# Rework of constant loading, generator pacing and the delta-rule block-inverse transpose in the hybrid layer kernel

A Trainium2 kernel in Tile, reviewed for correctness before it was run.

## The reference

~~~python
import math
import jax, jax.numpy as jnp
from jax import lax
import numpy as np
D_MODEL = 2048
BATCH = 1
SEQ = 512
DEPTH = 1
N_DN_HEADS = 6
DN_HEAD_DIM = 128
DN_WIDTH = N_DN_HEADS * DN_HEAD_DIM
DN_QKV_WIDTH = 3 * DN_WIDTH
DN_CONV = 4
DN_CHUNK = 64
DT_MIN = 0.001
DT_MAX = 0.1
N_SWA_HEADS = 6
N_SWA_KV = 2
SWA_HEAD_DIM = 128
SWA_WIDTH = N_SWA_HEADS * SWA_HEAD_DIM
SWA_KV_WIDTH = N_SWA_KV * SWA_HEAD_DIM
WINDOW = 128
SWA_BLOCK = 128
MEM_LEN = 256
N_MEM_HEADS = 4
MEM_HEAD_DIM = 128
MEM_WIDTH = N_MEM_HEADS * MEM_HEAD_DIM
N_BUCKETS = 32
MAX_DISTANCE = 128
N_BRANCHES = 3
D_FF = 4 * D_MODEL
EPS = 1e-6
IN_SIZES = [DN_QKV_WIDTH, DN_WIDTH, N_DN_HEADS, N_DN_HEADS,
            SWA_WIDTH, SWA_KV_WIDTH, SWA_KV_WIDTH, MEM_WIDTH, N_BRANCHES * D_MODEL]
IN_WIDTH = sum(IN_SIZES)
IN_SPLITS = [int(v) for v in np.cumsum(IN_SIZES[:-1])]
kernel_name = "hybrid_gdn_swa_memxattn_layer"
def rms_norm(x, w, eps=EPS):
    xf = x.astype(jnp.float32)
    y = xf * lax.rsqrt(jnp.mean(xf * xf, axis=-1, keepdims=True) + eps)
    return (y * w.astype(jnp.float32)).astype(x.dtype)
def l2_norm(x, eps=EPS):
    xf = x.astype(jnp.float32)
    return xf * lax.rsqrt(jnp.sum(xf * xf, axis=-1, keepdims=True) + eps)
def causal_depthwise_conv(x, w):
    k = w.shape[0]
    return lax.conv_general_dilated(
        x, w[:, None, :].astype(x.dtype), window_strides=(1,), padding=[(k - 1, 0)],
        dimension_numbers=("NWC", "WIO", "NWC"), feature_group_count=x.shape[-1])
def t5_bucket(dist):
    n = jnp.maximum(dist, 0)
    max_exact = N_BUCKETS // 2
    nf = jnp.maximum(n, 1).astype(jnp.float32)
    large = max_exact + (jnp.log(nf / max_exact) / math.log(MAX_DISTANCE / max_exact)
                         * (N_BUCKETS - max_exact)).astype(jnp.int32)
    large = jnp.minimum(large, N_BUCKETS - 1)
    return jnp.where(n < max_exact, n, large)
def gated_delta_rule(q, k, v, beta, g):
    B, S, H, DK = q.shape
    DV = v.shape[-1]
    C = DN_CHUNK
    NC = S // C
    def chunks(t):
        return t.reshape(B, NC, C, H, -1).transpose(0, 3, 1, 2, 4)
    q, k, v = chunks(q), chunks(k), chunks(v)
    beta = beta.reshape(B, NC, C, H).transpose(0, 3, 1, 2)
    G = jnp.cumsum(g.reshape(B, NC, C, H).transpose(0, 3, 1, 2), axis=-1)
    idx = jnp.arange(C)
    strict = idx[:, None] > idx[None, :]
    incl = idx[:, None] >= idx[None, :]
    dG = G[..., :, None] - G[..., None, :]
    decay_strict = jnp.exp(jnp.where(strict, dG, -jnp.inf))
    decay_incl = jnp.exp(jnp.where(incl, dG, -jnp.inf))
    kk = jnp.einsum("bhnid,bhnjd->bhnij", k, k)
    a_mat = jnp.eye(C, dtype=jnp.float32) + beta[..., None] * kk * decay_strict
    rhs = jnp.concatenate([v * beta[..., None], k * (beta * jnp.exp(G))[..., None]], axis=-1)
    sol = lax.linalg.triangular_solve(a_mat, rhs, left_side=True, lower=True, unit_diagonal=True)
    u, w = sol[..., :DV], sol[..., DV:]
    p = jnp.einsum("bhnid,bhnjd->bhnij", q, k) * decay_incl
    qg = q * jnp.exp(G)[..., None]
    kd = k * jnp.exp(G[..., -1:] - G)[..., None]
    gc = jnp.exp(G[..., -1])
    xs = (jnp.moveaxis(u, 2, 0), jnp.moveaxis(w, 2, 0), jnp.moveaxis(p, 2, 0),
          jnp.moveaxis(qg, 2, 0), jnp.moveaxis(kd, 2, 0), jnp.moveaxis(gc, 2, 0))
    def step(state, inp):
        u_c, w_c, p_c, qg_c, kd_c, gc_c = inp
        delta = u_c - jnp.einsum("bhcd,bhdv->bhcv", w_c, state)
        o_c = jnp.einsum("bhcd,bhdv->bhcv", qg_c, state) + jnp.einsum("bhij,bhjv->bhiv", p_c, delta)
        state = gc_c[..., None, None] * state + jnp.einsum("bhcd,bhcv->bhdv", kd_c, delta)
        return state, o_c
    s0 = jnp.zeros((B, H, DK, DV), jnp.float32)
    _, o = lax.scan(step, s0, xs)
    return o.transpose(1, 0, 3, 2, 4).reshape(B, S, H, DV)
def sliding_window_attention(q, k, v, sinks, rel_bias):
    B, S, HQ, D = q.shape
    HKV = k.shape[2]
    G = HQ // HKV
    L = SWA_BLOCK
    NB = S // L
    qb = q.reshape(B, NB, L, HKV, G, D)
    def windows(t):
        tp = jnp.pad(t, ((0, 0), (L, 0), (0, 0), (0, 0))).reshape(B, NB + 1, L, HKV, D)
        return jnp.concatenate([tp[:, :-1], tp[:, 1:]], axis=2)
    kw, vw = windows(k), windows(v)
    logits = jnp.einsum("bnqhgd,bnkhd->bnhgqk", qb, kw).astype(jnp.float32) * (D ** -0.5)
    qi = jnp.arange(L)[:, None]
    kj = jnp.arange(2 * L)[None, :]
    dist = qi - kj + L
    bias = rel_bias[t5_bucket(dist)].astype(jnp.float32)
    bias = bias.transpose(2, 0, 1).reshape(HKV, G, L, 2 * L)
    key_pos = jnp.arange(NB)[:, None, None] * L + kj[None] - L
    valid = (dist >= 0) & (dist < WINDOW) & (key_pos >= 0)
    logits = jnp.where(valid[None, :, None, None], logits + bias, -jnp.inf)
    sink = jnp.broadcast_to(sinks.astype(jnp.float32).reshape(HKV, G, 1, 1), logits.shape[:-1] + (1,))
    probs = jax.nn.softmax(jnp.concatenate([logits, sink], axis=-1), axis=-1)[..., :-1]
    out = jnp.einsum("bnhgqk,bnkhd->bnqhgd", probs.astype(v.dtype), vw)
    return out.reshape(B, S, HQ * D)
def memory_cross_attention(q, k, v):
    B, S, H, D = q.shape
    logits = jnp.einsum("bshd,bmhd->bhsm", q, k).astype(jnp.float32) * (D ** -0.5)
    probs = jax.nn.softmax(logits, axis=-1)
    return jnp.einsum("bhsm,bmhd->bshd", probs.astype(v.dtype), v).reshape(B, S, H * D)
def setup_inputs(seed: int = 0) -> dict:
    key = jax.random.key(seed)
    ks = jax.random.split(key, 24)
    f32 = jnp.float32
    L = DEPTH
    def nrm(k, shape, scale):
        return jax.random.normal(k, shape, f32) * scale
    def gain(k, shape):
        return 1.0 + 0.02 * jax.random.normal(k, shape, f32)
    dt = jnp.exp(jax.random.uniform(ks[23], (L, N_DN_HEADS), f32, math.log(DT_MIN), math.log(DT_MAX)))
    return {
        "x": nrm(ks[0], (BATCH, SEQ, D_MODEL), 1.0),
        "mem": nrm(ks[1], (BATCH, MEM_LEN, D_MODEL), 1.0),
        "attn_norm_w": gain(ks[2], (L, D_MODEL)),
        "w_in": nrm(ks[3], (L, D_MODEL, IN_WIDTH), D_MODEL ** -0.5),
        "dn_conv_w": nrm(ks[4], (L, DN_CONV, DN_QKV_WIDTH), DN_CONV ** -0.5),
        "dn_A_log": jnp.log(jax.random.uniform(ks[5], (L, N_DN_HEADS), f32, 1.0, 16.0)),
        "dn_dt_bias": dt + jnp.log(-jnp.expm1(-dt)),
        "dn_out_norm_w": gain(ks[6], (L, DN_HEAD_DIM)),
        "swa_q_norm_w": gain(ks[7], (L, SWA_HEAD_DIM)),
        "swa_k_norm_w": gain(ks[8], (L, SWA_HEAD_DIM)),
        "swa_sinks": nrm(ks[9], (L, N_SWA_HEADS), 0.5),
        "rel_bias": nrm(ks[10], (N_BUCKETS, N_SWA_HEADS), 0.5),
        "mem_norm_w": gain(ks[11], (L, D_MODEL)),
        "w_mem_kv": nrm(ks[12], (L, D_MODEL, 2 * MEM_WIDTH), D_MODEL ** -0.5),
        "xq_norm_w": gain(ks[13], (L, MEM_HEAD_DIM)),
        "xk_norm_w": gain(ks[14], (L, MEM_HEAD_DIM)),
        "p_dn": nrm(ks[15], (L, DN_WIDTH, D_MODEL), DN_WIDTH ** -0.5),
        "p_swa": nrm(ks[16], (L, SWA_WIDTH, D_MODEL), SWA_WIDTH ** -0.5),
        "p_mem": nrm(ks[17], (L, MEM_WIDTH, D_MODEL), MEM_WIDTH ** -0.5),
        "w_out": nrm(ks[18], (L, D_MODEL, D_MODEL), D_MODEL ** -0.5),
        "mlp_norm_w": gain(ks[19], (L, D_MODEL)),
        "w_mlp_up": nrm(ks[20], (L, D_MODEL, D_FF), D_MODEL ** -0.5),
        "w_mlp_down": nrm(ks[21], (L, D_FF, D_MODEL), D_FF ** -0.5),
    }
def reference(x, mem, attn_norm_w, w_in, dn_conv_w, dn_A_log, dn_dt_bias, dn_out_norm_w,
              swa_q_norm_w, swa_k_norm_w, swa_sinks, rel_bias, mem_norm_w, w_mem_kv,
              xq_norm_w, xk_norm_w, p_dn, p_swa, p_mem, w_out, mlp_norm_w, w_mlp_up, w_mlp_down):
    B, S, _ = x.shape
    M = mem.shape[1]
    f32 = jnp.float32
    for l in range(DEPTH):
        h = rms_norm(x, attn_norm_w[l])
        proj = h @ w_in[l]
        dn_qkv, dn_z, dn_b, dn_a, sq, sk, sv, mq, gate_logits = jnp.split(proj, IN_SPLITS, axis=-1)
        qkv = jax.nn.silu(causal_depthwise_conv(dn_qkv, dn_conv_w[l]))
        q_dn, k_dn, v_dn = jnp.split(qkv, 3, axis=-1)
        q_dn = l2_norm(q_dn.reshape(B, S, N_DN_HEADS, DN_HEAD_DIM)) * (DN_HEAD_DIM ** -0.5)
        k_dn = l2_norm(k_dn.reshape(B, S, N_DN_HEADS, DN_HEAD_DIM))
        v_dn = v_dn.reshape(B, S, N_DN_HEADS, DN_HEAD_DIM).astype(f32)
        beta = jax.nn.sigmoid(dn_b.astype(f32))
        g = -jnp.exp(dn_A_log[l].astype(f32)) * jax.nn.softplus(dn_a.astype(f32) + dn_dt_bias[l].astype(f32))
        o_dn = gated_delta_rule(q_dn, k_dn, v_dn, beta, g)
        z = dn_z.reshape(B, S, N_DN_HEADS, DN_HEAD_DIM).astype(f32)
        o_dn = (rms_norm(o_dn, dn_out_norm_w[l]) * jax.nn.silu(z)).astype(x.dtype).reshape(B, S, DN_WIDTH)
        q_s = rms_norm(sq.reshape(B, S, N_SWA_HEADS, SWA_HEAD_DIM), swa_q_norm_w[l])
        k_s = rms_norm(sk.reshape(B, S, N_SWA_KV, SWA_HEAD_DIM), swa_k_norm_w[l])
        v_s = sv.reshape(B, S, N_SWA_KV, SWA_HEAD_DIM)
        o_swa = sliding_window_attention(q_s, k_s, v_s, swa_sinks[l], rel_bias)
        mkv = rms_norm(mem, mem_norm_w[l]) @ w_mem_kv[l]
        mk, mv = jnp.split(mkv, 2, axis=-1)
        q_m = rms_norm(mq.reshape(B, S, N_MEM_HEADS, MEM_HEAD_DIM), xq_norm_w[l])
        k_m = rms_norm(mk.reshape(B, M, N_MEM_HEADS, MEM_HEAD_DIM), xk_norm_w[l])
        v_m = mv.reshape(B, M, N_MEM_HEADS, MEM_HEAD_DIM)
        o_mem = memory_cross_attention(q_m, k_m, v_m)
        gates = jax.nn.sigmoid(gate_logits.astype(f32)).astype(x.dtype).reshape(B, S, N_BRANCHES, D_MODEL)
        merged = (gates[:, :, 0] * (o_dn @ p_dn[l])
                  + gates[:, :, 1] * (o_swa @ p_swa[l])
                  + gates[:, :, 2] * (o_mem @ p_mem[l]))
        x = x + merged @ w_out[l]
        h2 = rms_norm(x, mlp_norm_w[l])
        x = x + jnp.square(jax.nn.relu(h2 @ w_mlp_up[l])) @ w_mlp_down[l]
    return x
_first_inputs = setup_inputs
def setup_inputs(seed=0):
    import zlib
    import numpy as np
    out = dict(_first_inputs(seed))
    spreads = {}
    factors = {'attn_norm_w': 4.684,
     'dn_A_log': 2.955,
     'dn_out_norm_w': 8.0,
     'swa_q_norm_w': 8.0,
     'swa_k_norm_w': 8.0,
     'swa_sinks': 8.0,
     'mem_norm_w': 8.0,
     'xq_norm_w': 8.0,
     'xk_norm_w': 8.0,
     'mlp_norm_w': 3.331}
    for name, (base, spread) in spreads.items():
        noise = np.random.default_rng([zlib.crc32(name.encode()), seed]).standard_normal(out[name].shape)
        drawn = base * np.exp(spread * noise) if base else spread * noise
        out[name] = __import__('jax').numpy.asarray(drawn.astype(out[name].dtype))
    for name, factor in factors.items():
        out[name] = (out[name] * factor).astype(out[name].dtype)
    return out
_drawn_inputs = setup_inputs
def setup_inputs(seed=0):
    import zlib
    import numpy as np
    out = dict(_drawn_inputs(seed))
    spreads = {}
    factors = {'dn_out_norm_w': 2.693,
     'swa_sinks': 200.0,
     'rel_bias': 123.208,
     'mlp_norm_w': 4.031,
     'swa_q_norm_w': 16.534,
     'swa_k_norm_w': 18.635,
     'mem_norm_w': 2.916,
     'xq_norm_w': 2.691,
     'xk_norm_w': 2.927}
    for name, (base, spread) in spreads.items():
        noise = np.random.default_rng([zlib.crc32(name.encode()), seed]).standard_normal(out[name].shape)
        drawn = base * np.exp(spread * noise) if base else spread * noise
        out[name] = __import__('jax').numpy.asarray(drawn.astype(out[name].dtype))
    for name, factor in factors.items():
        out[name] = (out[name] * factor).astype(out[name].dtype)
    return out
~~~

## The kernel before

This version passed the check below.

Parts that the change does not touch are left out, as marked.

~~~python
from contextlib import ExitStack
import concourse.bass as bass
import concourse.tile as tile
from concourse import mybir
from concourse._compat import with_exitstack
F32 = mybir.dt.float32
F32R = mybir.dt.float32r
BF16 = mybir.dt.bfloat16
AF = mybir.ActivationFunctionType
ALU = mybir.AluOpType
AX = mybir.AxisListType
P = 128
D = 2048
S = 512
NT = S // P
KT = D // P
NH = 6
HD = 128
DFF = 8192
EPS = 1e-6
NEG = -1.0e30
COL_DN = 0
COL_BA = 3072
COL_SQ = 3084
COL_SK = 3852
COL_SV = 4108
COL_MQ = 4364
COL_G = 4876
SCALE = HD ** -0.5
N_SLOTS = 71
YA, YB, YC, YX, YM = 10, 9, 5, 4, 14
RAWS = 6
SEVEN = (
# ... lines 34 to 42 left out
def tile_layer(ctx: ExitStack, tc: tile.TileContext, a, out: bass.AP):
    nc = tc.nc
    const = ctx.enter_context(tc.tile_pool(name="const", bufs=1))
    st = ctx.enter_context(tc.tile_pool(name="st", bufs=1))
    big = ctx.enter_context(tc.tile_pool(name="big", bufs=1))
    wp = ctx.enter_context(tc.tile_pool(name="wp", bufs=1))
    dram = ctx.enter_context(tc.tile_pool(name="dram", bufs=1, space=bass.MemoryType.DRAM))
    pacc = ctx.enter_context(tc.tile_pool(name="pacc", bufs=4, space=bass.MemoryType.PSUM))
    psm = ctx.enter_context(tc.tile_pool(name="psm", bufs=4, space=bass.MemoryType.PSUM))
    def T(name, dt=F32, shape=(P, 512)):
        return big.tile(list(shape), dt, tag="T", bufs=N_SLOTS, name=name)
    def acc_tile(name):
        return pacc.tile([P, 512], F32, tag="acc", name=name)
    def sm(name, shape=(P, 512)):
        return psm.tile(list(shape), F32, tag="sm", name=name)
    def small(name, n, tag=None, bufs=2):
        return st.tile([P, n], F32, tag=tag or name, bufs=bufs, name=name)
    def junk(n):
        return st.tile([P, n], BF16, tag="jk", bufs=2, padded_shape=[P, 512], name="jk")
    ident = const.tile([P, P], F32, name="ident")
# ... lines 63 to 73 left out
    vmem = const.tile([P, 16], F32, name="vmem")
    nc.vector.tensor_copy(out=vmem, in_=vps[:, 0:16])
    mhalf = const.tile([P, 16], F32, name="mhalf")
# ... lines 77 to 79 left out
    def wload(src, n):
        raw = wp.tile([P, 2, n], F32, tag="raw", bufs=RAWS, padded_shape=[P, 2, 512], name="raw")
# ... lines 82 to 87 left out
    def wsplit(raw, n):
        hi = wp.tile([P, 2, n], F32R, tag="whi", bufs=3, padded_shape=[P, 2, 512], name="whi")
        nc.scalar.copy(out=hi, in_=raw)
        lo = wp.tile([P, 2, n], F32R, tag="wlo", bufs=3, padded_shape=[P, 2, 512], name="wlo")
# ... lines 92 to 141 left out
    def mem_transposed(kp):
# ... lines 143 to 145 left out
        for k in range(2):
            kt = 2 * kp + k
            for t in range(2):
                nc.tensor.transpose(ps[:, k, t * P:(t + 1) * P], mem_p[t][kt // 4][:, (kt % 4) * P:(kt % 4 + 1) * P], ident)
        for k in range(2):
            kt = 2 * kp + k
# ... lines 152 to 155 left out
        accs = [acc_tile("kv") for _ in range(2)]
        for g in range(8):
            on_group(g)
            hi, lo = wload(rows(w_kv, 256 * g, c0, 512), 512)
            for t in range(2):
                for k in range(2):
                    ah, al = hm[2 * g + k]
                    c = slice(t * P, (t + 1) * P)
                    mm3(accs[t], ah[:, c], al[:, c], hi[:, k, :], lo[:, k, :], g == 0 and k == 0, g == 7 and k == 1)
                pump()
        return accs
    x_p = [[T("xx") for _ in range(4)] for _ in range(4)]
    def first(g):
        if g in (0, 2, 4):
            mem_load(g // 2 + 1)
        if g == 3:
            late_constants()
        if g >= 4:
            for c in range(4):
                nc.sync.dma_start(out=x_p[g - 4][c], in_=a["x"][0, (g - 4) * P:(g - 3) * P, c * 512:(c + 1) * 512])
        mem_transposed(g)
    vcol = const.tile([P, P], F32, name="vcol")
    wk_swa = const.tile([P, 1], F32, name="wk_swa")
    wk_mem = const.tile([P, 1], F32, name="wk_mem")
    def late_constants():
        vrow = T("vrow", shape=(P, P))
        nc.gpsimd.memset(vrow, 0.0)
        nc.scalar.dma_start(out=vrow[0:16], in_=a["attn_norm_w"].rearrange("o (r c) -> (o r) c", c=P))
        nc.scalar.dma_start(out=vrow[32:48], in_=a["mlp_norm_w"].rearrange("o (r c) -> (o r) c", c=P))
        nc.scalar.dma_start(out=vrow[48:120], in_=a["dn_conv_w"].rearrange("o t (r c) -> (o t r) c", c=P))
        for i, n in enumerate(("dn_out_norm_w", "swa_q_norm_w", "swa_k_norm_w", "xq_norm_w", "xk_norm_w")):
            nc.scalar.dma_start(out=vrow[120 + i:121 + i], in_=a[n])
        vps = sm("vps", (P, P))
        nc.tensor.transpose(vps, vrow, ident)
        nc.vector.tensor_copy(out=vcol, in_=vps)
        nc.vector.tensor_tensor(out=wk_swa, in0=vcol[:, 121:122], in1=vcol[:, 122:123], op=ALU.mult)
        nc.vector.tensor_tensor(out=wk_mem, in0=vcol[:, 123:124], in1=vcol[:, 124:125], op=ALU.mult)
    mk = kv_chunk(0, first)
    cm = const.tile([P, 5, P], F32, name="cm")
    nc.scalar.dma_start(out=cm, in_=a["c_mat"][:, P:].rearrange("p (a b) -> p a b", a=5))
    anti, tri, strict, sel0, sel1 = [cm[:, i, :] for i in range(5)]
    cc = const.tile([P, 5, 64], F32, name="cc")
    nc.scalar.dma_start(out=cc, in_=a["c_blk"].rearrange("p (a b) -> p a b", a=5))
    tri_c, strict_c, lev4, lev5, low16 = [cc[:, i, :] for i in range(5)]
    cw = const.tile([P, 4], F32, name="cw")
    nc.scalar.dma_start(out=cw, in_=a["c_sel"])
    tri_r = const.tile([P, P], F32R, name="tri_r")
    strict_r = const.tile([P, P], F32R, name="strict_r")
    nc.vector.tensor_copy(out=tri_r, in_=tri)
    nc.vector.tensor_copy(out=strict_r, in_=strict)
    brow = const.tile([P, 3, NH], F32, name="brow")
    for i, n in enumerate(("dn_A_log", "dn_dt_bias", "swa_sinks")):
        nc.scalar.dma_start(out=brow[:, i, :], in_=a[n][0].partition_broadcast(P))
    eye16 = const.tile([32, 256], F32, name="eye16")
    nc.scalar.dma_start(out=eye16, in_=a["c_eye"])
    hT = []
    def x_norm():
        pieces = []
        for t in range(4):
            row = []
            ss = small("ss_x", 4)
            for c in range(4):
                xt = x_p[t][c]
                nc.scalar.activation(out=junk(512), in_=xt, func=AF.Square, accum_out=ss[:, c:c + 1])
                row.append(xt)
                if c % 2:
                    yield
            tot = small("tot_x", 1)
            nc.vector.tensor_reduce(out=tot, in_=ss, axis=AX.X, op=ALU.add)
            nc.vector.tensor_scalar(out=tot, in0=tot, scalar1=1.0 / D, scalar2=EPS, op0=ALU.mult, op1=ALU.add)
            ri = small("ri_x", 1)
            rsqrt(ri, tot, 1)
            for c in range(4):
# ... lines 229 to 233 left out
        for kt in range(KT):
            ps = sm("tr", (P, 4, P))
            for t in range(4):
                nc.tensor.transpose(ps[:, t, :], pieces[t][kt // 4][:, (kt % 4) * P:(kt % 4 + 1) * P], ident)
            hh = T("h_h", F32R)
            hl = T("h_l", F32R)
            split_evac(ps.rearrange("p t c -> p (t c)"), vcol[:, kt:kt + 1], hh, hl)
            hT.append((hh, hl))
            if kt % 2:
                yield
    kmT = [T("kmT", shape=(P, 2, 256)) for _ in range(2)]
    rmem = const.tile([P, 2], F32, name="rmem")
    def mem_post():
        ss = small("ss_m", 8, bufs=1).rearrange("p (t c) -> p t c", t=2)
        for t in range(2):
            for c in range(4):
                nc.scalar.activation(out=junk(512), in_=mem_p[t][c], func=AF.Square, accum_out=ss[:, t, c:c + 1])
        tot = small("tot_m", 2, bufs=1)
        nc.vector.tensor_reduce(out=tot, in_=ss, axis=AX.X, op=ALU.add)
        nc.vector.tensor_scalar(out=tot, in0=tot, scalar1=1.0 / D, scalar2=EPS, op0=ALU.mult, op1=ALU.add)
        rsqrt(rmem, tot, 2)
        for _ in range(YM):
            yield
        mkn = []
        for t in range(2):
            nc.vector.tensor_scalar(out=mk_sb[t], in0=mk_sb[t], scalar1=rmem[:, t:t + 1], scalar2=None, op0=ALU.mult)
            s4 = small("mk_ss", 4)
            for h in range(4):
                nc.scalar.activation(out=junk(P), in_=mk_sb[t][:, h * P:(h + 1) * P], func=AF.Square, accum_out=s4[:, h:h + 1])
            nc.vector.tensor_scalar(out=s4, in0=s4, scalar1=1.0 / HD, scalar2=EPS, op0=ALU.mult, op1=ALU.add)
            rk = small("mk_r", 4)
            rsqrt(rk, s4, 4)
            m4 = mk_sb[t].rearrange("p (h d) -> p h d", h=4)
            nc.vector.tensor_tensor(out=m4, in0=m4, in1=rk.unsqueeze(2).broadcast_to([P, 4, P]), op=ALU.mult)
            mkn.append(m4)
            yield
        for _ in range(4):
            yield
        for hp in range(2):
            ps = sm("tr", (P, 2, 256))
            for j in range(2):
                for t in range(2):
                    nc.tensor.transpose(ps[:, j, t * P:(t + 1) * P], mkn[t][:, 2 * hp + j, :], ident)
            nc.vector.tensor_scalar(out=kmT[hp], in0=ps, scalar1=wk_mem, scalar2=None, op0=ALU.mult)
            yield
    mk_sb = []
    for t in range(2):
        m = T("mk_sb")
        nc.scalar.copy(out=m, in_=mk[t])
        mk_sb.append(m)
    xn = start(x_norm())
    mp_ = start(mem_post())
    mvp = kv_chunk(512, lambda g: pump(1))
    mv = []
    for t in range(2):
        m = T("mv")
        nc.scalar.activation(out=m, in_=mvp[t], func=AF.Copy, scale=rmem[:, t:t + 1])
        mv.append(m)
    finish(xn)
    toep = []
    def rel_tiles():
        oh = T("oh", shape=(P, 384))
        nc.scalar.dma_start(out=oh, in_=a["c_hot"])
        ng = T("ng", shape=(P, 384))
        nc.scalar.dma_start(out=ng, in_=a["c_neg"])
        rel = T("rel", shape=(P, P))
        nc.gpsimd.memset(rel, 0.0)
        nc.scalar.dma_start(out=rel[:32, :NH], in_=a["rel_bias"])
        yield
        bps = sm("bps", (P, 384))
        nc.tensor.matmul(bps, lhsT=rel, rhs=oh, start=True, stop=True)
        ev = T("ev", shape=(P, 384))
        nc.vector.tensor_tensor(out=ev, in0=bps, in1=ng, op=ALU.add)
        scr = dram.tile([NH, 384], F32, name="scr")
        nc.scalar.dma_start(out=scr, in_=ev[:NH, :])
        yield
        rvs = []
        for hp in range(NH // 2):
            rv = T("rv", shape=(P, 2, 256))
            for j in range(2):
                base = scr[2 * hp + j, :]
                nc.scalar.dma_start(out=rv[:, j, :], in_=bass.AP(tensor=base.tensor, offset=base.offset, ap=[[1, P], [1, 256]]))
            rvs.append(rv)
        yield
        for hp in range(NH // 2):
            tps = sm("tps", (P, 2, 256))
            for j in range(2):
                nc.tensor.matmul(tps[:, j, :], lhsT=anti, rhs=rvs[hp][:, j, :], start=True, stop=True)
            tt = T("toep", shape=(P, 2, 256))
            nc.vector.tensor_copy(out=tt, in_=tps)
            toep.extend([tt[:, 0, :], tt[:, 1, :]])
# ... lines 325 to 327 left out
    for g in range(8):
        raw = wp.tile([P, 2, 268], F32, tag="raw", bufs=RAWS, padded_shape=[P, 2, 512], name="raw")
# ... lines 330 to 339 left out
    for t in range(4):
        b_ = T("bak_sb", shape=(P, 268))
        nc.scalar.copy(out=b_, in_=accs[t][:, :268])
        bak.append(b_)
    beta = const.tile([P, 4, NH], F32, name="beta")
    gg = const.tile([P, 4, NH], F32, name="gg")
    eg = const.tile([P, 4, 4, NH], F32, name="eg")
    gr_ = const.tile([P, 4, NH], F32R, name="gr")
    gr = gr_.bitcast(F32)
    gl = const.tile([P, 4, NH], F32, name="gl")
    expG, expL, gc = eg[:, 0], eg[:, 1], (eg[:, 2], eg[:, 3])
    kT = [T("kT") for _ in range(2)]
    def th_(name):
        return small(name, 24, bufs=1).rearrange("p (t h) -> p t h", t=4)
    def decay():
        bb, xa, na = th_("bb"), th_("xa"), th_("na")
        for t in range(4):
            nc.vector.tensor_scalar(out=bb[:, t, :], in0=bak[t][:, 0:6], scalar1=-1.0, scalar2=None, op0=ALU.mult)
            nc.vector.tensor_tensor(out=xa[:, t, :], in0=bak[t][:, 6:12], in1=brow[:, 1, :], op=ALU.add)
        nc.scalar.activation(out=bb, in_=bb, func=AF.Exp)
        nc.vector.tensor_scalar(out=bb, in0=bb, scalar1=1.0, scalar2=None, op0=ALU.add)
# ... lines 361 to 386 left out
        for i, m in enumerate((tri, strict, sel0, sel1)):
            nc.tensor.matmul(gps[:, i, :], lhsT=m, rhs=gflat, start=True, stop=True)
        nc.scalar.activation(out=eg, in_=gps.rearrange("p i (t h) -> p i t h", h=NH), func=AF.Exp)
        yield
    def win_keys():
        kns = []
        for t in range(4):
            ss = small("k_ss", 2)
            for h in range(2):
                nc.scalar.activation(out=junk(P), in_=bak[t][:, 12 + h * P:12 + (h + 1) * P], func=AF.Square, accum_out=ss[:, h:h + 1])
            nc.vector.tensor_scalar(out=ss, in0=ss, scalar1=1.0 / HD, scalar2=EPS, op0=ALU.mult, op1=ALU.add)
            rk = small("k_r", 2)
            rsqrt(rk, ss, 2)
            kn = bak[t][:, 12:268].rearrange("p (h d) -> p h d", h=2)
            nc.vector.tensor_tensor(out=kn, in0=kn, in1=rk.unsqueeze(2).broadcast_to([P, 2, P]), op=ALU.mult)
            kns.append(kn)
            yield
        yield
        yield
        for h in range(2):
            kps = sm("kps", (P, 4, P))
            for t in range(4):
                nc.tensor.transpose(kps[:, t, :], kns[t][:, h, :], ident)
            nc.vector.tensor_scalar(out=kT[h], in0=kps.rearrange("p t c -> p (t c)"), scalar1=wk_swa, scalar2=None, op0=ALU.mult)
            yield
    dc_ = start(decay())
# ... lines 413 to 415 left out
    for t in range(4):
        if t % 2 == 0:
            v = T("vS", shape=(P, 2, 256))
        nc.scalar.copy(out=v[:, t % 2, :], in_=v4[t][:, :256])
        vS.append(v[:, t % 2, :])
    oT = {}
    def bc(x):
        return x.unsqueeze(2).broadcast_to([P, 4, P])
    def bc64(x):
        return x.unsqueeze(2).broadcast_to([P, 4, 64])
    def bm64(m):
        return m.unsqueeze(1).broadcast_to([P, 4, 64])
    def q_stats(qt):
        qp = sm("qp", (P, 4, P))
        for t in range(4):
            nc.tensor.transpose(qp[:, t, :], qt[:, t * P:(t + 1) * P], ident)
        ms = small("q_ms", 4, bufs=3)
        for t in range(4):
            nc.scalar.activation(out=junk(P), in_=qp[:, t, :], func=AF.Square, accum_out=ms[:, t:t + 1])
        nc.vector.tensor_scalar(out=ms, in0=ms, scalar1=1.0 / HD, scalar2=EPS, op0=ALU.mult, op1=ALU.add)
        rq = small("q_r", 4, bufs=3)
        rsqrt(rq, ms, 4)
        nc.vector.tensor_scalar(out=rq, in0=rq, scalar1=SCALE, scalar2=None, op0=ALU.mult)
        return rq
    def swa_head(h, qt):
        g = h // 3
        rq = q_stats(qt)
        yield
        o = None
        for b in range(2):
            lp = sm("lp", (P, 2, 256))
            lg = T("lg", shape=(P, 2, 256))
            for j in range(2):
                n = 2 * b + j
                qs = qt[:, n * P:(n + 1) * P]
                if n == 0:
                    nc.tensor.matmul(lp[:, j, P:], lhsT=qs, rhs=kT[g][:, 0:P], start=True, stop=True)
                    nc.gpsimd.memset(lg[:, j, 0:P], NEG)
                    nc.vector.scalar_tensor_tensor(out=lg[:, j, P:], in0=lp[:, j, P:], scalar=rq[:, n:n + 1], in1=toep[h][:, P:], op0=ALU.mult, op1=ALU.add)
                else:
                    nc.tensor.matmul(lp[:, j, :], lhsT=qs, rhs=kT[g][:, (n - 1) * P:(n + 1) * P], start=True, stop=True)
                    nc.vector.scalar_tensor_tensor(out=lg[:, j, :], in0=lp[:, j, :], scalar=rq[:, n:n + 1], in1=toep[h], op0=ALU.mult, op1=ALU.add)
            mx = small("mx", 2, bufs=4)
            nc.vector.tensor_reduce(out=mx, in_=lg, axis=AX.X, op=ALU.max)
            nc.vector.tensor_scalar(out=mx, in0=mx, scalar1=brow[:, 2, h:h + 1], scalar2=-1.0, op0=ALU.max, op1=ALU.mult)
            sums = small("sums", 2, bufs=4)
            for j in range(2):
                nc.scalar.activation(out=lg[:, j, :], in_=lg[:, j, :], func=AF.Exp, bias=mx[:, j:j + 1], accum_out=sums[:, j:j + 1])
            es = small("es", 2, bufs=4)
            nc.scalar.activation(out=es, in_=mx, func=AF.Exp, bias=brow[:, 2, h:h + 1])
            nc.vector.tensor_tensor(out=sums, in0=sums, in1=es, op=ALU.add)
            nc.vector.reciprocal(out=sums, in_=sums)
            nc.vector.tensor_tensor(out=lg, in0=lg, in1=sums.unsqueeze(2).broadcast_to([P, 2, 256]), op=ALU.mult)
            yield
            yield
            yield
            pt = sm("pt", (P, 4, P))
            ptS = T("ptS", shape=(P, 4, P))
            i0 = 1 if b == 0 else 0
            for i in range(i0, 4):
                nc.tensor.transpose(pt[:, i, :], lg[:, i // 2, (i % 2) * P:(i % 2 + 1) * P], ident)
            nc.scalar.copy(out=ptS[:, i0:, :], in_=pt[:, i0:, :])
            yield
            ops = sm("o_ps", (P, 256))
            for j in range(2):
                n = 2 * b + j
                oc = ops[:, j * P:(j + 1) * P]
                if n > 0:
                    nc.tensor.matmul(oc, lhsT=vS[n - 1][:, g * P:(g + 1) * P], rhs=ptS[:, 2 * j, :], start=True, stop=False)
                nc.tensor.matmul(oc, lhsT=vS[n][:, g * P:(g + 1) * P], rhs=ptS[:, 2 * j + 1, :], start=(n == 0), stop=True)
            if o is None:
                o = T("oT")
            nc.scalar.copy(out=o[:, b * 256:(b + 1) * 256], in_=ops)
            yield
        oT["s", h] = o
    def mem_head(h, qt):
# ... lines 492 to 494 left out
        for b in range(2):
            lp = sm("lp", (P, 2, 256))
            for j in range(2):
                t = 2 * b + j
                nc.tensor.matmul(lp[:, j, :], lhsT=qt[:, t * P:(t + 1) * P], rhs=kmT[h // 2][:, h % 2, :], start=True, stop=True)
            mx = small("mx", 2, bufs=4)
            nc.vector.tensor_reduce(out=mx, in_=lp, axis=AX.X, op=ALU.max)
            nc.vector.scalar_tensor_tensor(out=mx, in0=mx, scalar=-1.0, in1=rq[:, 2 * b:2 * b + 2], op0=ALU.mult, op1=ALU.mult)
            sums = small("sums", 2, bufs=4)
            lg = T("lg", shape=(P, 2, 256))
            for j in range(2):
                t = 2 * b + j
                nc.scalar.activation(out=lg[:, j, :], in_=lp[:, j, :], func=AF.Exp, scale=rq[:, t:t + 1], bias=mx[:, j:j + 1], accum_out=sums[:, j:j + 1])
            nc.vector.reciprocal(out=sums, in_=sums)
            nc.vector.tensor_tensor(out=lg, in0=lg, in1=sums.unsqueeze(2).broadcast_to([P, 2, 256]), op=ALU.mult)
            yield
            yield
            yield
            pt = sm("pt", (P, 4, P))
            ptS = T("ptS", shape=(P, 4, P))
            for i in range(4):
                nc.tensor.transpose(pt[:, i, :], lg[:, i // 2, (i % 2) * P:(i % 2 + 1) * P], ident)
            nc.scalar.copy(out=ptS, in_=pt)
            yield
            ops = sm("o_ps", (P, 256))
# ... lines 520 to 522 left out
            if o is None:
                o = T("oT")
            nc.scalar.copy(out=o[:, b * 256:(b + 1) * 256], in_=ops)
            yield
        oT["m", h] = o
    def queries(c0, heads, need):
        accs = feat_major([rows(w_in, 256 * g, c0, len(heads) * P) for g in range(8)], hT, len(heads))
        finish(*need)
        for j, nm in enumerate(heads):
            qt = T("qt")
            nc.scalar.copy(out=qt, in_=accs[j])
            start((swa_head if nm[0] == "s" else mem_head)(int(nm[1]), qt))
    queries(COL_MQ, ("m0", "m1", "m2", "m3"), (mp_,))
    pads = []
    for i in range(3):
        pd_ = T("pad", shape=(P, 4, P))
        nc.gpsimd.memset(pd_[64:128, 0:2, :], 0.0)
        nc.gpsimd.memset(pd_[0:64, 2:4, :], 0.0)
        pads.append(pd_)
    def dn_head(h, raws, z, zg):
# ... lines 543 to 546 left out
        WQ = [T("WQ", shape=(P, 2, 256)) for _ in range(2)]
        qv = [w_.rearrange("p t (a c) -> p t a c", a=4)[:, :, ::3, :] for w_ in WQ]
        kv_ = [w_.rearrange("p t (a c) -> p t a c", a=4)[:, :, 1:3, :] for w_ in WQ]
        def r4(y, i):
            return y[:, i * 256:(i + 1) * 256].rearrange("p (t a c) -> p t a c", t=2, a=2)
        for j in range(3):
            ti = j * NH + h
            w = [vcol[:, 48 + 18 * k + ti:49 + 18 * k + ti] for k in range(4)]
            raw = raws[j]
            c = T("conv")
            cv.append(c)
            nc.vector.tensor_scalar(out=c, in0=raw, scalar1=w[3], scalar2=None, op0=ALU.mult)
            for k in (2, 1, 0):
                d = 3 - k
                nc.vector.scalar_tensor_tensor(out=c[:, d:], in0=raw[:, :S - d], scalar=w[k], in1=c[:, d:], op0=ALU.mult, op1=ALU.add)
            nc.scalar.activation(out=raw, in_=c, func=AF.Sigmoid)
            if j == 2:
                nc.vector.tensor_tensor(out=c, in0=c, in1=raw, op=ALU.mult)
            else:
                for i in range(2):
                    nc.vector.tensor_tensor(out=(qv, kv_)[j][i], in0=r4(c, i), in1=r4(raw, i), op=ALU.mult)
            yield
        v = cv[2]
        def kt_(t, c=None):
            b0 = 64 if c is None else 64 + 64 * c
            return WQ[t // 2][:, t % 2, b0:b0 + (P if c is None else 64)]
        gt = T("gt", F32R, (P, 2, 4, 64))
        gs = T("gs", F32R, (P, 2, 4, 64))
        for i, part in enumerate((gr, gl)):
            nc.gpsimd.tensor_tensor(out=gt[:, i], in0=bm64(tri_c), in1=bc64(part[:, :, h]), op=ALU.mult)
            nc.gpsimd.tensor_tensor(out=gs[:, i], in0=bm64(strict_c), in1=bc64(part[:, :, h]), op=ALU.mult)
        sq = raws[0]
        for i in range(2):
            nc.scalar.copy(out=r4(sq, i), in_=qv[i])
        kp = sm("kp", (P, 4, P))
        for t in range(4):
            nc.tensor.transpose(kp[:, t, :], kt_(t), ident)
        ss = small("dn_ss", 8)
        for t in range(4):
            nc.scalar.activation(out=junk(P), in_=kp[:, t, :], func=AF.Square, accum_out=ss[:, 4 + t:5 + t])
        kd = T("kd", shape=(P, 4, P))
        nc.vector.tensor_tensor(out=kd, in0=kp, in1=bc(expL[:, :, h]), op=ALU.mult)
        vp = sm("vp", (P, 4, P))
        for t in range(4):
            nc.tensor.transpose(vp[:, t, :], v[:, t * P:(t + 1) * P], ident)
        V2 = T("V2", shape=(P, 4, P))
        nc.scalar.copy(out=V2, in_=vp)
        yield
        qp = sm("qp", (P, 4, P))
        for t in range(4):
            nc.tensor.transpose(qp[:, t, :], sq[:, t * P:(t + 1) * P], ident)
        for t in range(4):
            nc.scalar.activation(out=junk(P), in_=qp[:, t, :], func=AF.Square, accum_out=ss[:, t:t + 1])
        nc.vector.tensor_scalar(out=ss, in0=ss, scalar1=EPS, scalar2=None, op0=ALU.add)
        r = small("dn_r", 8)
        rsqrt(r, ss, 8)
        fq = small("dn_fq", 4, bufs=3)
        nc.vector.tensor_scalar(out=fq, in0=r[:, 0:4], scalar1=SCALE, scalar2=None, op0=ALU.mult)
        rb = small("dn_rb", 4)
        nc.vector.tensor_tensor(out=rb, in0=r[:, 4:8], in1=beta[:, :, h], op=ALU.mult)
        r2b = small("dn_r2b", 4)
        nc.vector.tensor_tensor(out=r2b, in0=rb, in1=r[:, 4:8], op=ALU.mult)
        nr2bg = small("dn_nr2bg", 4, bufs=3)
        nc.vector.scalar_tensor_tensor(out=nr2bg, in0=r2b, scalar=-1.0, in1=expG[:, :, h], op0=ALU.mult, op1=ALU.mult)
        yield
# ... lines 612 to 616 left out
        E = raws[1].rearrange("p (a t c) -> p a t c", a=2, t=4)
        nc.scalar.activation(out=E, in_=dp.rearrange("p a (t c) -> p a t c", t=4), func=AF.Exp)
        EL, EP = E[:, 0], E[:, 1]
        nc.gpsimd.tensor_tensor(out=EL, in0=EL, in1=bc64(r2b), op=ALU.mult)
        nc.gpsimd.tensor_tensor(out=EP, in0=EP, in1=bm64(tri_c), op=ALU.mult)
        nc.vector.tensor_tensor(out=V2, in0=V2, in1=bc(rb), op=ALU.mult)
        yield
        kk = sm("kk", (P, 2, 4, 64))
        for t in range(4):
            for c in range(2):
                rs = slice(64 * c, 64 * c + 64)
                ks = kt_(t, c)
                nc.tensor.matmul(kk[rs, 0, t, :], lhsT=ks, rhs=ks, start=True, stop=True)
                nc.tensor.matmul(kk[rs, 1, t, :], lhsT=ks, rhs=qv[t // 2][:, t % 2, c, :], start=True, stop=True)
        LL = cv[0].rearrange("p (a t c) -> p a t c", a=2, t=4)
        L = LL[:, 0]
        nc.vector.tensor_tensor(out=L, in0=kk[:, 0], in1=EL, op=ALU.mult)
        ml = EL
        nc.vector.tensor_tensor(out=ml, in0=L, in1=bm64(low16), op=ALU.mult)
        lc = small("dn_lc", 64)
        nc.vector.tensor_reduce(out=lc.rearrange("p (t c) -> p t c", t=4), in_=ml.rearrange("p t (b c) -> p t c b", b=4), axis=AX.X, op=ALU.add)
        sc = dram.tile([4, P, 16], F32, tag="sc1", bufs=2, name="sc1")
        nc.scalar.dma_start(out=sc.rearrange("t i c -> i t c"), in_=lc.rearrange("p (t c) -> p t c", t=4))
        lb = zg[0:32, 0:256]
        nc.scalar.dma_start(out=lb, in_=sc.rearrange("t (b r) c -> (t b) (r c)", r=16))
        PT = EP
        nc.vector.tensor_tensor(out=PT, in0=kk[:, 1], in1=EP, op=ALU.mult)
        for _ in range(YB):
            yield
        X = zg[0:32, 256:512]
        nc.vector.tensor_copy(out=X, in_=eye16)
        X3 = X.rearrange("p (r c) -> p r c", r=16)
        L3 = lb.rearrange("p (r c) -> p r c", r=16)
        for j in range(15):
            n, m = 15 - j, j + 1
            tmp = st.tile([32, 64], F32, tag="xt", bufs=2, name="xt")
            t3 = tmp[:, :n * m].rearrange("p (r c) -> p r c", c=m)
            nc.vector.tensor_tensor(out=t3, in0=L3[:, j + 1:, j:j + 1].broadcast_to([32, n, m]), in1=X3[:, j:j + 1, 0:m].broadcast_to([32, n, m]), op=ALU.mult)
            nc.vector.tensor_tensor(out=X3[:, j + 1:, 0:m], in0=X3[:, j + 1:, 0:m], in1=t3, op=ALU.subtract)
            if j in (2, 5, 8, 11):
                yield
        sc = dram.tile([32, 256], F32, tag="sc2", bufs=2, name="sc2")
        nc.scalar.dma_start(out=sc, in_=X)
        tcm = small("dn_tc", 64)
        nc.scalar.dma_start(out=tcm.rearrange("p (t c) -> p t c", t=4), in_=sc.rearrange("(t b) (r c) -> (b r) t c", t=4, r=16))
        for _ in range(YA):
            yield
        TR = cv[1].rearrange("p (a t c) -> p a t c", a=2, t=4)
        Tm, R = TR[:, 0], TR[:, 1]
        nc.gpsimd.tensor_tensor(
            out=Tm.rearrange("p t (b c) -> p t b c", b=4),
            in0=tcm.rearrange("p (t c) -> p t c", t=4).unsqueeze(2).broadcast_to([P, 4, 4, 16]),
            in1=cw.unsqueeze(1).unsqueeze(3).broadcast_to([P, 4, 4, 16]),
            op=ALU.mult,
        )
        Lm4, Lm5 = ml, LL[:, 1]
        nc.gpsimd.tensor_tensor(out=Lm4, in0=L, in1=bm64(lev4), op=ALU.mult)
        nc.gpsimd.tensor_tensor(out=Lm5, in0=L, in1=bm64(lev5), op=ALU.mult)
        yield
        yield
        def bmm(ps, lt, rh):
            for t in range(4):
                for c in range(2):
                    rs = slice(64 * c, 64 * c + 64)
                    nc.tensor.matmul(ps[rs, t, :], lhsT=lt[rs, t, :], rhs=rh(rs, t), start=True, stop=True)
        up = sm("up", (P, 4, 64))
        bmm(up, Tm, lambda rs, t: ident[rs, rs])
        nc.scalar.copy(out=R, in_=up)
        yield
        yield
        for l, Lm in ((4, Lm4), (5, Lm5)):
            xps = sm("xps", (P, 4, 64))
            bmm(xps, Lm, lambda rs, t: R[rs, t, :])
            Xm = Lm
            nc.scalar.copy(out=Xm, in_=xps)
            yield
            yy = sm("yy", (P, 2, 4, 64))
            bmm(yy[:, 0], Tm, lambda rs, t: Xm[rs, t, :])
            if l == 4:
                bmm(yy[:, 1], Xm, lambda rs, t: Tm[rs, t, :])
                nc.vector.tensor_tensor(out=R, in0=R, in1=yy[:, 0], op=ALU.subtract)
                nc.vector.tensor_tensor(out=Tm, in0=Tm, in1=yy[:, 1], op=ALU.subtract)
            else:
                nc.vector.tensor_tensor(out=R, in0=R, in1=yy[:, 0], op=ALU.subtract)
            yield
        yield
        o_tok = t4(v)
        so = small("dn_so", 4, bufs=3)
        Sst = None
        def window(flat, t, c):
            b0, at = (t - 1, 1) if c or t == 3 else (t, 0)
            return flat[:, 256 + 64 * b0:384 + 64 * b0], slice(64 * at, 64 * at + 64)
        for t in range(4):
            for c in range(2):
                rs = slice(64 * c, 64 * c + 64)
                ro = slice(64 - 64 * c, 128 - 64 * c)
                tmp, delta = [pads[h % 3][:, 2 * c + i, :] for i in range(2)]
                if Sst is None:
                    nc.vector.tensor_copy(out=tmp[rs, :], in_=V2[rs, t, :])
                else:
                    ps1 = sm("ps1", (P, P))
                    nc.tensor.matmul(ps1, lhsT=WQ[t // 2][:, t % 2, 128 * c:128 * c + 128], rhs=Sst, start=True, stop=True)
                    nc.vector.scalar_tensor_tensor(out=tmp[rs, :], in0=ps1[ro, :], scalar=nr2bg[rs, t:t + 1], in1=V2[rs, t, :], op0=ALU.mult, op1=ALU.add)
                    nc.scalar.activation(out=o_tok[rs, t, :], in_=ps1[rs, :], func=AF.Copy, scale=expG[rs, t, h:h + 1])
                    yield
                dps = sm("dps", (P, P))
                lt, at = window(cv[1], t, c)
                nc.tensor.matmul(dps, lhsT=lt, rhs=tmp, start=True, stop=True)
                nc.scalar.copy(out=delta[rs, :], in_=dps[at, :])
                yield
                if not (t == 3 and c == 1):
                    ps2 = sm("ps2", (P, P))
                    nc.tensor.matmul(ps2, lhsT=kd[:, t, :], rhs=delta, start=True, stop=True)
                    Sn = st.tile([P, P], F32, tag="state", bufs=4, name="state")
                    if Sst is None:
                        nc.vector.tensor_copy(out=Sn, in_=ps2)
                    else:
                        nc.vector.scalar_tensor_tensor(out=Sn, in0=Sst, scalar=gc[c][:, t, h:h + 1], in1=ps2, op0=ALU.mult, op1=ALU.add)
                    Sst = Sn
                ps3 = sm("ps3", (P, P))
                lt, at = window(raws[1], t, c)
                nc.tensor.matmul(ps3, lhsT=lt, rhs=delta, start=True, stop=True)
                if t == 0 and c == 0:
                    nc.scalar.copy(out=o_tok[rs, t, :], in_=ps3[at, :])
                else:
                    nc.vector.tensor_tensor(out=o_tok[rs, t, :], in0=o_tok[rs, t, :], in1=ps3[at, :], op=ALU.add)
                yield
            nc.scalar.activation(out=junk(P), in_=o_tok[:, t, :], func=AF.Square, accum_out=so[:, t:t + 1])
        f2 = small("dn_f2", 4)
        nc.vector.tensor_tensor(out=f2, in0=fq, in1=fq, op=ALU.mult)
        nc.vector.tensor_tensor(out=f2, in0=f2, in1=so, op=ALU.mult)
        nc.vector.tensor_scalar(out=f2, in0=f2, scalar1=1.0 / HD, scalar2=EPS, op0=ALU.mult, op1=ALU.add)
        ro_ = small("dn_ro", 4)
        rsqrt(ro_, f2, 4)
        nc.vector.tensor_tensor(out=ro_, in0=ro_, in1=fq, op=ALU.mult)
# ... lines 752 to 812 left out
    ssx = const.tile([P, 4, 4], F32, name="ssx")
# ... lines 814 to 832 left out
    r2 = const.tile([P, 4], F32, name="r2")
# ... lines 834 to 838 left out
    NE = 8
    nr2 = const.tile([P, 4], F32, name="nr2")
# ... lines 841 to 878 left out
    def down_steps(e_, u):
# ... lines 880 to 894 left out
        def step(n, c):
            at, bt, ct = SEVEN[n]
            def prepare():
                factors(n)
                ws = []
                for i in range(2):
                    raws = []
                    for k0, m0, _ in bt:
                        raw = wp.tile([P, 2, 512], F32, tag="raw", bufs=RAWS, name="raw")
# ... lines 904 to 991 left out
_INS = [
# ... lines 993 to 996 left out
def kernel(**inputs):
# ... lines 998 to 1004 left out
    for n, v in data.items():
        arrays[f"in_{n}_dram"] = v
        aps[n] = nc.dram_tensor(f"in_{n}_dram", v.shape, mybir.dt.from_np(v.dtype), kind="ExternalInput").ap()
    o = nc.dram_tensor("out_0_dram", (1, S, D), F32, kind="ExternalOutput").ap()
# ... lines 1009 to 1013 left out
~~~

## The change

The change moves small constant loads from the Activation queue to the GpSimd queue and issues the norm and conv rows at the first group, transposing them only after the first key/value chunk. It adds yield points to the memory statistics and to the depthwise conv, so that long Vector and Scalar runs interleave better with matmuls. Sliding-window heads issue both logit matmuls of a block before the Vector work. In the delta rule, the transposed 16x16 inverses come back through a second DRAM bounce and fill `R` directly, which removes eight small identity matmuls, a PSUM evacuation and two waits.

~~~diff
--- before.py
+++ after.py
@@ -167,48 +167,50 @@
     x_p = [[T("xx") for _ in range(4)] for _ in range(4)]
     def first(g):
         if g in (0, 2, 4):
             mem_load(g // 2 + 1)
-        if g == 3:
+        if g == 0:
             late_constants()
         if g >= 4:
             for c in range(4):
                 nc.sync.dma_start(out=x_p[g - 4][c], in_=a["x"][0, (g - 4) * P:(g - 3) * P, c * 512:(c + 1) * 512])
         mem_transposed(g)
     vcol = const.tile([P, P], F32, name="vcol")
     wk_swa = const.tile([P, 1], F32, name="wk_swa")
     wk_mem = const.tile([P, 1], F32, name="wk_mem")
+    vrow = T("vrow", shape=(P, P))
     def late_constants():
-        vrow = T("vrow", shape=(P, P))
         nc.gpsimd.memset(vrow, 0.0)
-        nc.scalar.dma_start(out=vrow[0:16], in_=a["attn_norm_w"].rearrange("o (r c) -> (o r) c", c=P))
-        nc.scalar.dma_start(out=vrow[32:48], in_=a["mlp_norm_w"].rearrange("o (r c) -> (o r) c", c=P))
-        nc.scalar.dma_start(out=vrow[48:120], in_=a["dn_conv_w"].rearrange("o t (r c) -> (o t r) c", c=P))
+        nc.gpsimd.dma_start(out=vrow[0:16], in_=a["attn_norm_w"].rearrange("o (r c) -> (o r) c", c=P))
+        nc.gpsimd.dma_start(out=vrow[32:48], in_=a["mlp_norm_w"].rearrange("o (r c) -> (o r) c", c=P))
+        nc.gpsimd.dma_start(out=vrow[48:120], in_=a["dn_conv_w"].rearrange("o t (r c) -> (o t r) c", c=P))
         for i, n in enumerate(("dn_out_norm_w", "swa_q_norm_w", "swa_k_norm_w", "xq_norm_w", "xk_norm_w")):
-            nc.scalar.dma_start(out=vrow[120 + i:121 + i], in_=a[n])
+            nc.gpsimd.dma_start(out=vrow[120 + i:121 + i], in_=a[n])
+    def turn_constants():
         vps = sm("vps", (P, P))
         nc.tensor.transpose(vps, vrow, ident)
         nc.vector.tensor_copy(out=vcol, in_=vps)
         nc.vector.tensor_tensor(out=wk_swa, in0=vcol[:, 121:122], in1=vcol[:, 122:123], op=ALU.mult)
         nc.vector.tensor_tensor(out=wk_mem, in0=vcol[:, 123:124], in1=vcol[:, 124:125], op=ALU.mult)
     mk = kv_chunk(0, first)
+    turn_constants()
     cm = const.tile([P, 5, P], F32, name="cm")
-    nc.scalar.dma_start(out=cm, in_=a["c_mat"][:, P:].rearrange("p (a b) -> p a b", a=5))
+    nc.gpsimd.dma_start(out=cm, in_=a["c_mat"][:, P:].rearrange("p (a b) -> p a b", a=5))
     anti, tri, strict, sel0, sel1 = [cm[:, i, :] for i in range(5)]
     cc = const.tile([P, 5, 64], F32, name="cc")
-    nc.scalar.dma_start(out=cc, in_=a["c_blk"].rearrange("p (a b) -> p a b", a=5))
+    nc.gpsimd.dma_start(out=cc, in_=a["c_blk"].rearrange("p (a b) -> p a b", a=5))
     tri_c, strict_c, lev4, lev5, low16 = [cc[:, i, :] for i in range(5)]
     cw = const.tile([P, 4], F32, name="cw")
-    nc.scalar.dma_start(out=cw, in_=a["c_sel"])
+    nc.gpsimd.dma_start(out=cw, in_=a["c_sel"])
     tri_r = const.tile([P, P], F32R, name="tri_r")
     strict_r = const.tile([P, P], F32R, name="strict_r")
     nc.vector.tensor_copy(out=tri_r, in_=tri)
     nc.vector.tensor_copy(out=strict_r, in_=strict)
     brow = const.tile([P, 3, NH], F32, name="brow")
     for i, n in enumerate(("dn_A_log", "dn_dt_bias", "swa_sinks")):
-        nc.scalar.dma_start(out=brow[:, i, :], in_=a[n][0].partition_broadcast(P))
+        nc.gpsimd.dma_start(out=brow[:, i, :], in_=a[n][0].partition_broadcast(P))
     eye16 = const.tile([32, 256], F32, name="eye16")
-    nc.scalar.dma_start(out=eye16, in_=a["c_eye"])
+    nc.gpsimd.dma_start(out=eye16, in_=a["c_eye"])
     hT = []
     def x_norm():
         pieces = []
         for t in range(4):
@@ -247,8 +249,10 @@
         ss = small("ss_m", 8, bufs=1).rearrange("p (t c) -> p t c", t=2)
         for t in range(2):
             for c in range(4):
                 nc.scalar.activation(out=junk(512), in_=mem_p[t][c], func=AF.Square, accum_out=ss[:, t, c:c + 1])
+                if c % 2:
+                    yield
         tot = small("tot_m", 2, bufs=1)
         nc.vector.tensor_reduce(out=tot, in_=ss, axis=AX.X, op=ALU.add)
         nc.vector.tensor_scalar(out=tot, in0=tot, scalar1=1.0 / D, scalar2=EPS, op0=ALU.mult, op1=ALU.add)
         rsqrt(rmem, tot, 2)
@@ -292,14 +296,14 @@
     finish(xn)
     toep = []
     def rel_tiles():
         oh = T("oh", shape=(P, 384))
-        nc.scalar.dma_start(out=oh, in_=a["c_hot"])
+        nc.gpsimd.dma_start(out=oh, in_=a["c_hot"])
         ng = T("ng", shape=(P, 384))
-        nc.scalar.dma_start(out=ng, in_=a["c_neg"])
+        nc.gpsimd.dma_start(out=ng, in_=a["c_neg"])
         rel = T("rel", shape=(P, P))
         nc.gpsimd.memset(rel, 0.0)
-        nc.scalar.dma_start(out=rel[:32, :NH], in_=a["rel_bias"])
+        nc.gpsimd.dma_start(out=rel[:32, :NH], in_=a["rel_bias"])
         yield
         bps = sm("bps", (P, 384))
         nc.tensor.matmul(bps, lhsT=rel, rhs=oh, start=True, stop=True)
         ev = T("ev", shape=(P, 384))
@@ -449,12 +453,16 @@
                 n = 2 * b + j
                 qs = qt[:, n * P:(n + 1) * P]
                 if n == 0:
                     nc.tensor.matmul(lp[:, j, P:], lhsT=qs, rhs=kT[g][:, 0:P], start=True, stop=True)
+                else:
+                    nc.tensor.matmul(lp[:, j, :], lhsT=qs, rhs=kT[g][:, (n - 1) * P:(n + 1) * P], start=True, stop=True)
+            for j in range(2):
+                n = 2 * b + j
+                if n == 0:
                     nc.gpsimd.memset(lg[:, j, 0:P], NEG)
                     nc.vector.scalar_tensor_tensor(out=lg[:, j, P:], in0=lp[:, j, P:], scalar=rq[:, n:n + 1], in1=toep[h][:, P:], op0=ALU.mult, op1=ALU.add)
                 else:
-                    nc.tensor.matmul(lp[:, j, :], lhsT=qs, rhs=kT[g][:, (n - 1) * P:(n + 1) * P], start=True, stop=True)
                     nc.vector.scalar_tensor_tensor(out=lg[:, j, :], in0=lp[:, j, :], scalar=rq[:, n:n + 1], in1=toep[h], op0=ALU.mult, op1=ALU.add)
             mx = small("mx", 2, bufs=4)
             nc.vector.tensor_reduce(out=mx, in_=lg, axis=AX.X, op=ALU.max)
             nc.vector.tensor_scalar(out=mx, in0=mx, scalar1=brow[:, 2, h:h + 1], scalar2=-1.0, op0=ALU.max, op1=ALU.mult)
@@ -558,9 +566,12 @@
             nc.vector.tensor_scalar(out=c, in0=raw, scalar1=w[3], scalar2=None, op0=ALU.mult)
             for k in (2, 1, 0):
                 d = 3 - k
                 nc.vector.scalar_tensor_tensor(out=c[:, d:], in0=raw[:, :S - d], scalar=w[k], in1=c[:, d:], op0=ALU.mult, op1=ALU.add)
+                if k:
+                    yield
             nc.scalar.activation(out=raw, in_=c, func=AF.Sigmoid)
+            yield
             if j == 2:
                 nc.vector.tensor_tensor(out=c, in0=c, in1=raw, op=ALU.mult)
             else:
                 for i in range(2):
@@ -658,18 +669,24 @@
         sc = dram.tile([32, 256], F32, tag="sc2", bufs=2, name="sc2")
         nc.scalar.dma_start(out=sc, in_=X)
         tcm = small("dn_tc", 64)
         nc.scalar.dma_start(out=tcm.rearrange("p (t c) -> p t c", t=4), in_=sc.rearrange("(t b) (r c) -> (b r) t c", t=4, r=16))
+        nc.scalar.copy(out=lb.rearrange("p (c r) -> p c r", c=16), in_=X3.rearrange("p r c -> p c r"))
+        sct = dram.tile([32, 256], F32, tag="sc3", bufs=2, name="sc3")
+        nc.scalar.dma_start(out=sct, in_=lb)
+        trm = small("dn_tr", 64)
+        nc.scalar.dma_start(out=trm.rearrange("p (t c) -> p t c", t=4), in_=sct.rearrange("(t b) (r c) -> (b r) t c", t=4, r=16))
         for _ in range(YA):
             yield
         TR = cv[1].rearrange("p (a t c) -> p a t c", a=2, t=4)
         Tm, R = TR[:, 0], TR[:, 1]
-        nc.gpsimd.tensor_tensor(
-            out=Tm.rearrange("p t (b c) -> p t b c", b=4),
-            in0=tcm.rearrange("p (t c) -> p t c", t=4).unsqueeze(2).broadcast_to([P, 4, 4, 16]),
-            in1=cw.unsqueeze(1).unsqueeze(3).broadcast_to([P, 4, 4, 16]),
-            op=ALU.mult,
-        )
+        for dst, blk in ((Tm, tcm), (R, trm)):
+            nc.gpsimd.tensor_tensor(
+                out=dst.rearrange("p t (b c) -> p t b c", b=4),
+                in0=blk.rearrange("p (t c) -> p t c", t=4).unsqueeze(2).broadcast_to([P, 4, 4, 16]),
+                in1=cw.unsqueeze(1).unsqueeze(3).broadcast_to([P, 4, 4, 16]),
+                op=ALU.mult,
+            )
         Lm4, Lm5 = ml, LL[:, 1]
         nc.gpsimd.tensor_tensor(out=Lm4, in0=L, in1=bm64(lev4), op=ALU.mult)
         nc.gpsimd.tensor_tensor(out=Lm5, in0=L, in1=bm64(lev5), op=ALU.mult)
         yield
@@ -678,13 +695,8 @@
             for t in range(4):
                 for c in range(2):
                     rs = slice(64 * c, 64 * c + 64)
                     nc.tensor.matmul(ps[rs, t, :], lhsT=lt[rs, t, :], rhs=rh(rs, t), start=True, stop=True)
-        up = sm("up", (P, 4, 64))
-        bmm(up, Tm, lambda rs, t: ident[rs, rs])
-        nc.scalar.copy(out=R, in_=up)
-        yield
-        yield
         for l, Lm in ((4, Lm4), (5, Lm5)):
             xps = sm("xps", (P, 4, 64))
             bmm(xps, Lm, lambda rs, t: R[rs, t, :])
             Xm = Lm
~~~

## The check

The check is the build for the chip, then a run in the instruction-level simulator with its race detector on. The run must end, and the outputs must be finite and agree with the reference within bounds. The ways it can end:

A. it passes
B. a data race: two accesses to the same memory (SBUF, PSUM or DRAM) that nothing orders, a PSUM bank conflict among them
C. a semaphore race: a wait that different increments can meet, or an increment or clear that is not ordered with a wait and can change what the wait sees
D. deadlock or hang: instructions wait on each other for ever, whether the build finds the cycle, the simulator stops, or the run times out
E. NaN or inf turns up in an output or on the way
F. wrong values: finite, but they differ from the reference by more than the check allows
G. a read of memory that was never written or still holds another tile's data, or an access out of bounds
H. the build refuses the kernel: no space, an operand or instruction that the hardware rules do not allow, or a check of the builder such as low-precision accumulation
I. the chip stops the program with an error

## The review, before the run

**Transposed inverse.** This is the only new arithmetic.
- `lb.rearrange("p (c r) -> p c r", c=16)` receives `X3.rearrange("p r c -> p c r")`, so `lb[p, 16c+r] = X[p, r, c]`. That is X transposed, row-major.
- The bounce through `sct` uses the same `(t b) (r c) -> (b r) t c` map as `tcm`, so `trm[16b+r, t, c] = X[8t+b, c, r]`.
- Multiplying by `cw` puts each block on the diagonal of its 64-block, as for `Tm`. So `R` is `Tm` transposed, which is what `bmm(up, Tm, ident[rs, rs])` produced.
- All 128 partitions and 256 columns each of `Tm` and `R` are written, so the later 128-column `window(cv[1], t, c)` reads nothing unwritten.

**Reuse of `lb`.** It is half of `zg[0:32]`. Its last readers are the `L3` products of the 15-step loop, which precede the copy in code order, and the tile tracker orders them. `X` is the other half, so its store to `sc2` does not overlap. `sc3` and `dn_tr` copy the patterns of `sc2` and `dn_tc`, and nothing else shares those tags.

**Constants.** `vrow` takes its slot at the memset in group 0.
- The memset covers rows 16–31 and 125–127, which no DMA fills. The DMAs follow on tracked overlaps.
- `vcol`, `wk_swa` and `wk_mem` are now written after `kv_chunk(0, first)`. Visible consumers (`split_evac` in `x_norm`, `kmT`, `win_keys`, the conv weights) all come later.
- No moved load transposes, so the GpSimd queue may carry them.

**`rmem`.** Previously it was written before the first `yield` of `mem_post`. Now four yields precede `rsqrt(rmem, tot, 2)`, while `mv` reads `rmem` right after `kv_chunk(512, ...)`. That chunk calls `pump(1)` and `pump()` in each of eight groups, at least 16 calls. The `pump()` calls step both live generators, so `mem_post` gets at least eight steps. `kmT` moves later but `finish(*need)` on `mp_` still guards it.

**Sliding-window logits.** `lp` is one 2 KiB bank. Both matmuls are closed groups on disjoint columns. The Trainium skill's PSUM page says `first_mm` clears bits, not data, so the first result survives. `lp[:, 0, 0:P]` is unwritten for n = 0 and is not read; the memset of `lg` covers those columns.

**`pads[h % 3]`.** Sharing is protected only by code order: a `tmp` write and its matmul are separated by yields. The new yields sit before the scan and delay every head alike. The scan keeps its 23 yields, so the offset between heads' scans equals their start offset, as before. A hidden `finish` between starts would only separate scans further.

**SBUF space.**
- `T` takes 71 × 2048 = 145408 bytes. The weight pool takes 24576 + 12288 + 12288.
- That is 194560 of the 208 KiB the skill's SBUF page leaves usable, so 18432 remain.
- Visible constants are about 8.2 KB and small tiles about 8.1 KB. `dn_tr` adds 512 bytes.
- It should fit with about 1 KB over, though some allocations are hidden.

**Slot order, the place of least trust.** Nine more yields per head spread the first writes of `conv`, `WQ`, `gt`, `gs`, `kd` and `V2` over about twelve steps.
- The next head's raw tiles may now precede this head's `kd` and `V2` in tag `T`, while `kp` and `vp` hold two of the four `sm` banks.
- A head holds about 14 slots at most. `hT`, the pads and the earlier outputs hold roughly 45–52, so about 19–26 are free.
- An older head in its scan needs no new `T` slot. It can finish through the remaining `sm` banks and release about eight.
- The next head's `WQ` come after this head's `kd` in tag order, so the two heads do not block each other. Concurrent window heads waiting for `lg` could tighten this, and their scheduling is hidden.

**Numerics.** The values are unchanged. The transpose is now an exact copy.

Chances: A 74%, B 2%, C 1%, D 9%, E 1%, F 4%, G 3%, H 5%, I 1%.

Forecast: A

## The result

The version passed the check. It also gave the right result on a Trainium2 chip.

## Which parts matter

Each of these was run through the same check:

- the change without its part at lines 194 to 210 (from `cm = const.tile([P, 5, P], F32, name="cm")`) of the kernel before: was refused by the build ("  line 1020, in kernel: with tile.TileContext(nc) as tc:")
- the change without its part at lines 251 to 301 (from `tot = small("tot_m", 2, bufs=1)`) of the kernel before: passed the check

## Why

**The new path for `R`.** Before, `R` came from `bmm(up, Tm, lambda rs, t: ident[rs, rs])`, which is `Tm` transposed within each 64-row block.
- Now the copy `out=lb.rearrange("p (c r) -> p c r", c=16), in_=X3.rearrange("p r c -> p c r")` puts `X[p, r, c]` at position `16c+r` of `lb`.
- The load into `trm` uses the same map as the load into `tcm`, `(t b) (r c) -> (b r) t c`. So partition `16b+r` of `trm` receives `X[8t+b, c, r]`.
- The loop `for dst, blk in ((Tm, tcm), (R, trm))` spreads both with the same `cw`. Transposing a block-diagonal matrix transposes each block in place, so the two routes agree.
- Leaving the two sides of the rearrangement in the same order would have made `R` a copy of `Tm`. The values would be finite and wrong (not run).

**Reuse of `lb`.** The copy overwrites the buffer that `L3` reads. The last `L3` read is in the 15-trip loop before it in code order, and Tile's access history makes the copy wait. `X` is `zg[0:32, 256:512]` and `lb` is `zg[0:32, 0:256]`, so storing `X` to `sc2` does not meet the copy. The store of `lb` to `sct` and the load from it are ordered as a write and a read of one DRAM tile. `sc3` and `dn_tr` are declared with `bufs=2`, like their siblings. The same copy placed before the loop would have destroyed the operand (not run).

**Split constants.** `late_constants` fills `vrow` at group 0, and `turn_constants()` is now the only writer shown of `vcol`, `wk_swa` and `wk_mem`.
- It stands straight after `mk = kv_chunk(0, first)`, before `start(x_norm())` and `start(mem_post())`, whose code reads `vcol` and `wk_mem`.
- The memset still covers the rows of `vrow` that no DMA fills.
- The run without the part at lines 194 to 210 was refused by the build. By the diff header, `cm = const.tile` is line 194 and its DMA is line 195. A part that begins at 194 therefore appears to include the inserted call.
- Without the call, nothing shown writes three constant tiles that later code reads, which would fit a refusal when the `TileContext` closes. The message printed is only that `with` line, so the cause is inferred.

**`rmem` behind four new yields.** `mv` reads `rmem` after `kv_chunk(512, lambda g: pump(1))`. Each of eight groups makes three calls, one `pump(1)` and a `pump()` for each of the two `t`, 24 in all. What one call steps is in lines left out; that the generator gets past its four yields in time is shown by the pass. With too few pumps the read would have come first in code order. The run without lines 251 to 301 passed. That part holds these yields and the queue moves in `rel_tiles`, so neither is needed for correctness.

**Window logits.** Both matmuls into `lp` are now traced before either Vector read. The two outputs are disjoint columns and each is a closed group with `start=True, stop=True`. By the Trainium skill's page "PSUM — Partial Sum Buffer", a starting matmul clears bits and not data, so the first logits survive. Columns `0:P` for block 0 stay unwritten, and only `lp[:, j, P:]` is read there.

**Pacing of the heads.** The conv yields add nine per head, and two after `up` are gone. `raws[j]` and `c` belong to one head, so another generator running between the sigmoid and the multiply cannot disturb them. Six heads share three `pads` by `h % 3`, so heads `h` and `h + 3` use the same one.

**Not settled.** The rule that starts the heads, the body of `pump`, and the full list of live `T` tiles are in lines left out. That the 71 slots and the pads hold under the new pacing is shown by the pass, not by a count. No run removed the conv yields or the new `R` path alone.

## On a chip

The version also gave the right result on a Trainium2 chip, so the pass leaves nothing open on values for that run. What the simulator does not settle is the gain: by the Trainium skill's page "SBUF — State Buffer", loads issued from GpSimd need its cores to write descriptors, and these wait while a Vector instruction in a two-port mode holds the shared port. No timing was shown.

## The review in hindsight

The forecast was right. The step that decided it was index work on the only new arithmetic: "`trm[16b+r, t, c] = X[8t+b, c, r]`", and from there "So `R` is `Tm` transposed". It then checked that the copy into `lb` follows the last `L3` read and that the store of `X` touches the other half of `zg`.

The count for `rmem` was also done with numbers, four yields against at least sixteen pump calls (the printed code makes 24, since `pump()` stands inside the loop over `t`), and the pass agrees. The run without that part shows only that the new yields are not needed.

One small omission: "The new yields sit before the scan and delay every head alike" does not mention the two yields deleted after `up`. They also sit before the scan and are the same for every head, so the conclusion stands. The review noted that `vcol`, `wk_swa` and `wk_mem` are written later and that their consumers come after. It could have added that `turn_constants()` is their only writer in the code shown, which is what the refused run points to. The 9% for a deadlock rested on lines left out.

## What to carry to other kernels

When a transpose on the tensor engine is replaced by a rearranged copy and a DRAM bounce, write out one element's index through every map and compare it with the old product. When a setup function is split in two, check that the second half is called, and called in code order before every reader of what it writes; the cut that appears to drop that call was refused by the build. When yields are added ahead of a write that other code reads, count the pumps that run before the read.
